# A change to a kernel

A Trainium2 kernel in raw Bass. Each change is traced through the code before it is run; then its result is given, and at the end why.

## The inputs

From the reference program:

~~~python
D_MODEL = 2048
BATCH = 1
SEQ = 256
DEPTH = 1
CHUNK = 64
D_MIX = D_MODEL
NORM_EPS = 1e-6
DSA_WIDTH = D_MIX // 2
DSA_HEAD_DIM = 128
DSA_HEADS = DSA_WIDTH // DSA_HEAD_DIM
IDX_HEADS = 16
IDX_DIM = 64
TOPK_MAX = 256
ROPE_THETA = 10000.0
RWKV_WIDTH = D_MIX - DSA_WIDTH
RWKV_HEAD_DIM = 64
RWKV_HEADS = RWKV_WIDTH // RWKV_HEAD_DIM
DECAY_LORA = 64
AICL_LORA = 64
GATE_LORA = 160
GN_EPS = 64e-5
N_GROUPS = 4
EXPERTS_PER_GROUP = 4
N_EXPERTS = N_GROUPS * EXPERTS_PER_GROUP
TOP_K_IN_GROUP = 2
D_EXPERT = 512
DSA_SPLITS = (DSA_WIDTH, DSA_WIDTH, DSA_WIDTH, IDX_HEADS * IDX_DIM, IDX_DIM, IDX_HEADS)
RWKV_SPLITS = (RWKV_WIDTH, DECAY_LORA, RWKV_WIDTH, RWKV_WIDTH, AICL_LORA, GATE_LORA)
DSA_COLS = sum(DSA_SPLITS)
RWKV_COLS = sum(RWKV_SPLITS)
IN_COLS = DSA_COLS + RWKV_COLS
MIX_WIDTH = D_MODEL // 2
N_BRANCHES = 3
EPS = 1e-6
CHUNK_2 = 128
GM_WIDTH = MIX_WIDTH
GM_GROUP_CH = 128
GM_GROUPS = GM_WIDTH // GM_GROUP_CH
S5_WIDTH = MIX_WIDTH
S5_GROUP_CH = 16
def setup_inputs(seed=0):
    out = dict(first_inputs(seed))
    for name, value in second_inputs(seed + 1).items():
        if name != "x":
            out[name + "_2"] = value
    return out
def setup_inputs(seed=0):
    import zlib
    import numpy as np
    out = dict(_drawn_inputs(seed))
    spreads = {}
    factors = {'q_gain': 6.494,
     'k_gain': 8.0,
     'k_k': 24.227,
     'ln_x_w': 16.124,
     'ln_x_b': 24.054,
     'b_route_group': 8.0,
     'b_route_expert': 29.539,
     'b_gate_2': 7.335,
     'gm_norm_g_2': 43.128,
     's5_lambda_re_2': 64.0,
     's5_lambda_im_2': 50.304,
     's5_log_dt_2': 51.856,
     's5_b_re_2': 64.0,
     's5_b_im_2': 64.0,
     's5_c_re_2': 64.0,
     's5_c_im_2': 64.0,
     's5_b_glu_2': 200.0,
     'g_ffn': 4.439,
     'gm_b_s_2': 19.545,
     's5_w_glu_2': 17.887,
     'norm1_g_2': 4.545,
     's5_d_2': 3.271,
     'norm2_g_2': 8.0}
    for name, (base, spread) in spreads.items():
        noise = np.random.default_rng([zlib.crc32(name.encode()), seed]).standard_normal(out[name].shape)
        drawn = base * np.exp(spread * noise) if base else spread * noise
        out[name] = __import__('jax').numpy.asarray(drawn.astype(out[name].dtype))
    for name, factor in factors.items():
        out[name] = (out[name] * factor).astype(out[name].dtype)
    return out
~~~

## The kernel

This version passes the check below. Parts that the changes do not touch are left out, as marked.

~~~python
from contextlib import ExitStack
import numpy as np
import concourse.bass as bass
from concourse import mybir
F32 = mybir.dt.float32
F32R = mybir.dt.float32r
ALU = mybir.AluOpType
ACT = mybir.ActivationFunctionType
AX_X = mybir.AxisListType.X
P = 128
T = 256
D = 2048
KT = D // P
MIX = D // 2
MT = MIX // P
# ... lines 16 to 24 left out
RING = 4
WORK = 27600
PIECE = 2 * UNIT
BANKS = 4
S5_TILES = 32
NEG = -1.0e30
DECAY = float(np.exp(-0.5))
MOE_UNITS = 12
TILES = 3
def expert_tiles(r):
    return TT if r == 0 else 1
HALF = P // 2
LAST = NG - 1
# ... lines 38 to 42 left out
    for before, x in zip(experts, experts[1:]):
# ... lines 44 to 58 left out
MOE_ORDER = moe_order()
# ... lines 60 to 66 left out
    taken, turned, place, before = [0] * BANKS, 0, {}, {}
# ... lines 68 to 80 left out
    for at, (r, j, w, k) in enumerate(MOE_ORDER):
# ... lines 82 to 85 left out
        if at in TURNED_AT:
            x = TURNED_AT[at]
            before[x] = turned
            tiles(*x, "T")
            turned += expert_tiles(x[0])
    for n in range(4):
        for tt in range(TT):
# ... lines 93 to 99 left out
    first, uses = {}, {}
    for name, n, taken in SECTIONS:
        first[name], uses[name] = u, use
# ... lines 103 to 105 left out
U0, B0, UNITS = offsets()
MOE_SLOTS = (4, 5, 0, 1, 2, 3)
def slot(u):
    return MOE_SLOTS[(u - U0["moe"]) % len(MOE_SLOTS)] if U0["moe"] <= u < U0["p2"] else u % RING
def loads(u):
    n = u - U0["moe"]
    if n < 0:
        return u // RING + 1
    if u < U0["p2"]:
        return n // len(MOE_SLOTS) + 1 + (U0["moe"] // RING if slot(u) < RING else 0)
    moe = U0["p2"] - U0["moe"]
    return u // RING + 1 - moe // RING + moe // len(MOE_SLOTS)
R_HOT, R_GROUP, R_EXPERT, R_ORDER, R_KEY, R_DONE = 7, 8, 13, 20, 25, 53
VEC = {}
# ... lines 120 to 149 left out
    same = lambda n: i // n == j // n
# ... lines 151 to 171 left out
        self.sem, self.number, self.taken = sem, {step: n + 1 for n, step in enumerate(order)}, 0
# ... lines 173 to 178 left out
S5_FIRST, S5_END = 21, 21 + 3 * MT
# ... lines 180 to 225 left out
def build(nc, A, out):
    ctx = ExitStack()
    with ctx:
        def sb(name, shape):
            return ctx.enter_context(nc.sbuf_tensor(name, shape, F32))
        def sem(name):
            return ctx.enter_context(nc.semaphore(name))
        V = sb("V", [P, NV])
        RS = sb("RS", [P, T])
# ... lines 235 to 239 left out
        def split_memory(kind, suffix, pieces):
# ... lines 241 to 243 left out
            with ExitStack() as c:
                return [c.enter_context(nc.sbuf_tensor(n + suffix, shape, kind)) for n, shape in shapes]
        def split_places(kind, suffix, pieces):
# ... lines 247 to 249 left out
            with ExitStack() as c:
                return [c.enter_context(nc.sbuf_tensor(n + suffix, shape, kind)) for n, shape in shapes][6:]
        ring, HT, YT, XT, C, SQ, work = split_memory(F32, "", [WORK])
        ring_r, HT_r, YT_r, XT_r, C_r, SQ_r, *work_r = split_memory(F32R, "_r", [PIECE] * (WORK // PIECE) + [WORK % PIECE])
        _, XG = split_places(F32R, "_tokens", [2 * PIECE, TILES * PIECE])
        PG = ctx.enter_context(nc.psum_tensor("PG", [P, BANKS, 512], F32))
        PX = ctx.enter_context(nc.psum_tensor("PX", [P, 4, 512], F32))
        def con(name):
            return C[:, CON[name][0]:CON[name][1]]
        def vec(name, i=0):
            return V[:, VEC[name][0] + i:VEC[name][0] + i + 1]
        taken = [0]
        def area(n, at=None):
            if at is not None:
                taken[0] = at
            a = work[:, taken[0]:taken[0] + n]
            taken[0] += n
            assert taken[0] <= WORK, taken[0]
            return a
        def cube(a, n):
            return a.rearrange("p (a b) -> p a b", a=n)
        def rounded_floats(at, n):
            assert at % PIECE + n <= PIECE
            return work_r[at // PIECE][:, at % PIECE:at % PIECE + n]
        def rounded(at, n):
            return cube(rounded_floats(at, n * T), n)
# ... lines 276 to 282 stand in the diff
        hid_hi, hid_lo = sem("mlp_hidden_high"), sem("mlp_hidden_low")
        bank_free = [sem(f"bank_free{i}") for i in range(BANKS)]
# ... lines 285 to 306 left out
        g_out, g_hi = (sem("gathered_" + n) for n in ("tokens", "high"))
# ... lines 308 to 311 left out
        y_hi, y_lo = (sem("expert_out_" + n) for n in ("high", "low"))
        s_small = sem("smallest_scalar")
# ... lines 314 to 321 stand in the diff
            "outputs", "outputs_taken", "gelu"))
        pool_chain = sem("pool_chain")
# ... lines 324 to 328 left out
        c_zero, s_yb = sem("s5_zeroed"), sem("glu_out")
        DQ = cube(area(DSA_TILES * T, 0), DSA_TILES)
# ... lines 331 to 340 left out
        MBK = area(4 * T).rearrange("p (h tt a n) -> p h tt a n", h=2, tt=TT, a=2)
        MKK = area(4 * T).rearrange("p (h tt a n) -> p h tt a n", h=2, tt=TT, a=2)
# ... lines 343 to 345 left out
        ZP, ZT = area(P), area(P)
# ... lines 347 to 355 left out
        MSB = cube(area(16 * T), 16)
# ... lines 357 to 368 left out
        xt = XT[:, :, :].rearrange("p a t -> p (a t)")
# ... lines 370 to 380 left out
        H_HI, H_LO = rounded(0, KT), rounded(PIECE, KT)
# ... lines 382 to 407 left out
        S5IN = cube(area(MT * T, 0), MT)
        UV = cube(area(2 * MT * T), 2 * MT)
        QKV = cube(area(3 * MT * T), 3 * MT)
        gates_at = taken[0]
# ... lines 412 to 430 stand in the diff
        GVT = xt[:, 0:2048].rearrange("p (tt n) -> p tt n", tt=TT)
        AVT = xt[:, 2048:4096].rearrange("p (tt n) -> p tt n", tt=TT)
        SPAT = cube(area(MT * P, gates_at + 28 * T), MT)
        SPAT_B = area(MT * P)
        ZS, LN_, SP_, WW = (cube(area(2 * 384), 2) for _ in range(4))
        M_HI = rounded(gates_at, KT)
        HID = cube(area(KT * T, gates_at), KT)
        HID_LO, HID_HI = rounded(gates_at, KT), HT_r
        H2_HI, H2_LO = rounded(gates_at + 2 * KT * T, KT), rounded(gates_at + KT * T, KT)
# ... lines 440 to 452 stand in the diff
            return bank_free[use % BANKS]
        def times_taken(use):
            return use // BANKS + (MOE_TAKEN[use % BANKS] - max(MOE_TAKEN) if use >= B0["p2"] else 0)
        def wait_bank(eng, use, more=0):
            if use >= BANKS:
                eng.wait_ge(free_bank(use), times_taken(use) + more)
        def wait_taken(eng, use, more=0):
# ... lines 460 to 464 left out
        def wait_expert_bank(eng, *key):
            eng.wait_ge(expert_free(*key), B0["moe"] // BANKS + MOE_PLACE[key][1])
        def wait_expert_taken(eng, *key):
            eng.wait_ge(expert_free(*key), B0["moe"] // BANKS + MOE_PLACE[key][1] + 1)
        ADDED = [B0["wo"], None, B0["wo2"], B0["mlp"] + 72 + KT]
        def added(eng, q, n, tt):
            if q == 1:
                wait_expert_taken(eng, "scatter", n, tt)
# ... lines 473 to 479 stand in the diff
            if h % 4 == 2:
                return rounded_floats(WORK - UNIT // 2, UNIT // 2)
# ... lines 482 to 485 left out
        def half_high(act, h):
            u, c = h // 2, slice(h % 2 * (UNIT // 2), (h % 2 + 1) * (UNIT // 2))
            act.wait_ge(slot_full[u % RING], 16 * (u // RING + 1))
            if h >= 4:
                act.wait_ge(unit_done if h % 2 else half_done, u - 1)
            act.activation(high_half(h), ring[:, u % RING, c], ACT.Copy).then_inc(w_hi, 1)
        def half_low(eng, h):
            u, c = h // 2, slice(h % 2 * (UNIT // 2), (h % 2 + 1) * (UNIT // 2))
            eng.wait_ge(w_hi, h + 1)
            eng.tensor_tensor(ring_r[:, u % RING, c], ring[:, u % RING, c], high_half(h).bitcast(F32),
                              ALU.subtract).then_inc(w_lo, 1)
# ... lines 497 to 512 left out
        def split_high(act, u, more=0, first=False):
            act.wait_ge(slot_full[slot(u)], 16 * loads(u) + more * 4)
            if not first:
                act.wait_ge(unit_done, u - 1 - (U0["moe"] + 2 <= u <= U0["p2"]) + more)
            for h in range(2):
                c = slice(h * UNIT // 2, (h + 1) * UNIT // 2)
                act.activation(w_high(u)[:, c], weights(u)[:, c], ACT.Copy).then_inc(w_hi, 1)
        def split_low(dve, u, more=0):
            for h in range(2):
                c = slice(h * UNIT // 2, (h + 1) * UNIT // 2)
                dve.wait_ge(w_hi, 2 * split_count(u) + h + 1 + more * 2)
                dve.tensor_tensor(w_low(u)[:, c], weights(u)[:, c], w_high(u)[:, c].bitcast(F32),
                                  ALU.subtract).then_inc(w_lo, 1)
# ... lines 526 to 533 left out
        def tile_high(act, q, k):
            weight, high, _ = PARTS[q]
# ... lines 536 to 547 left out
        def _(sp):
# ... lines 549 to 563 left out
            for n, (r, j, w, k) in enumerate(MOE_ORDER):
# ... lines 565 to 567 left out
                at = group[r] + (U0["moe"] + j * MOE_UNITS + "GUD".index(w) * 4 + k)
                if n > 1:
                    sp.wait_ge(unit_done, u + 1 - (RING if n < len(MOE_SLOTS) else len(MOE_SLOTS)))
                sp.dma_start(weights(u), A["weights"][bass.ds(at, 1), :, :].rearrange("o p n -> p (o n)")) \
                  .then_inc(slot_full[slot(u)], 16)
# ... lines 573 to 576 left out
                    sp.dma_start(out[tt * P:tt * P + P, n * 512:n * 512 + 512],
                                 OUT[:, tt, n * 512:n * 512 + 512]).then_inc(s_out, 16)
# ... lines 579 to 594 stand in the diff
                down = tiles == 4
                for t in range(1 if down else tiles):
                    if t % 2 == 0:
                        wait_bank(pe, use + t // 2, free)
                        if down:
                            wait_bank(pe, use + 1, free)
                    for n, k in enumerate(order):
                        if t == 0 and n == 0:
                            pe.wait_ge(w_lo, s + 1 if k == 0 else s + 2)
                        elif t == 0 and n == kts // 2:
                            pe.wait_ge(w_lo, s + 2)
                        if before and t == 0:
                            before(k)
                        for t_ in (range(tiles) if down else (t,)):
                            o = PG[:, (use + t_ // 2) % BANKS, (t_ % 2) * T:(t_ % 2) * T + T]
                            c = slice((k * tiles + t_) * P, (k * tiles + t_) * P + P)
                            wh, wl = w_high(u)[:, c], w_low(u)[:, c]
                            pe.matmul(o, wh, high[:, k, :], start=(n == 0 and not (down and t_ % 2)), stop=False,
                                      skip_group_check=True)
                            pe.matmul(o, wh, low[:, k, :], start=False, stop=False, skip_group_check=True)
                            last = pe.matmul(o, wl, high[:, k, :], start=False, stop=(n == kts - 1),
                                             skip_group_check=True)
                last.then_inc(unit_done, 1)
# ... lines 618 to 975 left out
            def expert_in(n, r, j, what, part):
# ... lines 977 to 981 left out
                for kk in range(4):
# ... lines 983 to 986 left out
                    for i in range(expert_tiles(r)):
# ... lines 988 to 990 left out
                        if r == LAST:
                            both = slots(r - 1)[:, k * P:k * P + P]
                            pe.matmul(o, both, wh, start=(k == 0), stop=False, skip_group_check=True)
                            mm = pe.matmul(o[0:HALF, :], both[:, 0:HALF], wl, start=False, stop=(k == KT - 1),
                                           skip_group_check=True)
# ... lines 996 to 1020 left out
            def expert_out(n, r, j, d):
# ... lines 1022 to 1032 left out
                for k in range(4):
# ... lines 1034 to 1036 left out
                    for i in range(expert_tiles(r)):
# ... lines 1038 to 1043 left out
                        first, last = k == 0 and (r == 0 or j == 0), k == 3 and (r == 0 or j == EPG - 1)
                        if r == LAST:
                            pe.matmul(o, HE_BOTH[:, k, :], wh, start=first, stop=False, skip_group_check=True)
                            mm = pe.matmul(o[0:HALF, :], HE_BOTH[:, k, 0:HALF], wl, start=False, stop=last,
                                           skip_group_check=True)
# ... lines 1049 to 1079 left out
                    expert_turn(*TURNED_AT[n])
            for n in range(4):
                scatter(n)
# ... lines 1083 to 1137 stand in the diff
                    for k in range(MT):
                        pe.wait_ge(g_sq, k + 1)
# ... lines 1140 to 1192 left out
            for j in range(4):
                split_unit(U0["glu"] + j, B0["glu"] + j, S5_HI, XT_r[:, MT:KT, :], kts=MT, tiles=2,
                           before=fours("s5", j == 0))
            for n in range(3):
                high, low = ((YA_HI, YA_LO), (YT_r[:, MT:KT, :], YT_r[:, 0:MT, :]), (YC_HI, YC_LO))[n]
                for j in range(8):
                    split_unit(U0["br"] + 8 * n + j, B0["br"] + 8 * n + j, high, low, kts=MT, tiles=2,
                               before=fours(("ya", "yb", "yc")[n], j == 0))
            for n in range(4):
                for part in range(4):
                    tokens_unit(U0["wo2"] + 4 * n + part, B0["wo2"] + TT * n, part, M_HI, HT_r, part == 0, part == 3,
                                before=None if n else lambda k: pe.wait_ge(x_lo, SPLIT_AT["merged"] + k // 4 + 1))
# ... lines 1205 to 1210 left out
            def block_of_hidden(i, first=False):
                u, use = U0["mlp"], B0["mlp"]
                for t in range(KT):
                    split_unit(u + t, use + t, H2_HI, H2_LO, more=i * 32, free=i * 6,
                               before=whole_input if first and t == 0 else None)
                for n in range(4):
                    for part in range(4):
                        tokens_unit(u + KT + 4 * n + part, use + KT + TT * n, part, HID_HI, HID_LO, part == 0,
                                    part == 3, more=i * 32, free=i * 6,
                                    before=None if n else lambda k: pe.wait_ge(hid_lo, i * KT + (k + 1)))
# ... lines 1221 to 1224 left out
        def _(act):
            n_chain = [0]
            def link(ins):
                n_chain[0] += 1
                ins.then_inc(act_chain, 1)
                act.wait_ge(act_chain, n_chain[0])
# ... lines 1231 to 1477 left out
            def after_unit(n):
                r, j, what, part = MOE_ORDER[n]
# ... lines 1480 to 1533 left out
            act.dma_start(S5B, A["s5_b"].rearrange("p (c i n) -> p c i n", c=2, i=S5_TILES)).then_inc(c_par, 16)
            act.dma_start(S5C, A["s5_c"].rearrange("p (c i n) -> p c i n", c=2, i=S5_TILES)).then_inc(c_par, 16)
            split_high(act, U0["p2"] + 1)
            v = lambda name: V[:, VEC[name][0]:VEC[name][1]]
# ... lines 1538 to 1545 stand in the diff
                   .then_inc(free_bank(use), 1)
                if n == 3:
                    act.wait_ge(c_dve, 1)
                    act.activation(S_MAG, S_LR, ACT.Exp)
                    act.activation(S_SIN, S_R, ACT.Sin)
                    act.activation(S_COS, S_R, ACT.Sin, scale=0.5).then_inc(c_act, 1)
                if n == 8:
                    act.wait_ge(c_par, 32)
                    act.wait_ge(c_zero, 1)
                    for c in range(2):
                        for h in range(2):
# ... lines 1557 to 1574 stand in the diff
                        if k >= 4:
                            act.wait_ge(g_sum, k - 3)
                        act.activation(SQ[:, k % 4, :], UV[:, MT + k, :], ACT.Square).then_inc(g_sq, 1)
                elif g == 1:
                    act.wait_ge(g_ms, 1)
                    act.activation(RS[:, :], RS[:, :], ACT.Sqrt).then_inc(g_rt, 1)
                elif g in (3, 4):
                    for q in range(4):
                        act.wait_ge(g_t, 4 * (g - 3) + q + 1)
                        dst = (GVT, AVT)[g - 3]
                        act.activation(dst[:, q // 2, 4 * P * (q % 2):4 * P * (q % 2) + 4 * P], PX[:, q, :],
                                       ACT.Copy).then_inc(g_tt, 1)
# ... lines 1587 to 1681 left out
        def _(dve):
            n_chain = [0]
            def link(ins):
                n_chain[0] += 1
                ins.then_inc(dve_chain, 1)
                dve.wait_ge(dve_chain, n_chain[0])
# ... lines 1688 to 1837 left out
                dve.tensor_tensor(Q_, DT, bc("ident"), ALU.add)
# ... lines 1839 to 2069 left out
                    dve.scalar_tensor_tensor(gathered(k, 1), g[:, 0:TILES - 1, :], vec("g_ffn", k),
                                             gathered(k)[:, 0:TILES - 1, :].bitcast(F32), ALU.mult, ALU.subtract)
                    both = slots(LAST - 1)[:, k * P:k * P + P]
                    dve.scalar_tensor_tensor(both[:, HALF:P], g[:, TILES - 1, 0:HALF], vec("g_ffn", k),
                                             both[:, 0:HALF].bitcast(F32), ALU.mult, ALU.subtract) \
# ... lines 2075 to 2104 left out
            def after_unit(n):
                r, j, what, part = MOE_ORDER[n]
# ... lines 2107 to 2134 left out
                            dve.tensor_tensor(HE_BOTH[:, :, HALF:P], cube(expert_bank(*x, "T", i), 4)[:, :, 0:HALF],
                                              HE_BOTH[:, :, 0:HALF].bitcast(F32), ALU.subtract) \
                               .then_inc(expert_free(*x, "T", i), 1)
                            continue
                        dve.tensor_tensor(HE_LO[x[0] > 0][:, i, :], expert_bank(*x, "T", i),
                                          HE_HI[x[0] > 0][:, i, :].bitcast(F32), ALU.subtract) \
# ... lines 2141 to 2162 left out
            for tt in range(TT):
                dve.tensor_scalar(DIAG[:, tt, :], con("ident"), RT[:, 1, tt:tt + 1], None, ALU.mult).then_inc(s_diag, 1)
# ... lines 2165 to 2167 left out
            def s5_angles():
# ... lines 2169 to 2174 left out
                link(ts(S_N, S_N, -12582912.0, None, ALU.add))
                src = S_TH
                for part in (6.28125, 0.0019350051879882812, 3.019915981956753e-07):
                    link(dve.scalar_tensor_tensor(S_R, S_N, -part, src, ALU.mult, ALU.add))
# ... lines 2179 to 2185 stand in the diff
                dve.wait_ge(c_act, 2)
# ... lines 2187 to 2192 stand in the diff
                link(tt(S_B, v("lam_im"), v("lam_im"), ALU.mult))
                link(tt(S_DEN, S_A, S_B, ALU.add))
                dve.reciprocal(S_DEN, S_DEN)
                tt(S_A, S_ABR, v("lam_re"), ALU.mult)
                link(tt(S_B, S_ABI, v("lam_im"), ALU.mult))
                link(tt(S_KR, S_A, S_B, ALU.add))
                tt(S_A, S_ABI, v("lam_re"), ALU.mult)
                link(tt(S_B, S_ABR, v("lam_im"), ALU.mult))
# ... lines 2201 to 2232 stand in the diff
                tt(x1, bu(1), er, ALU.mult)
                link(tt(t1, bu(0), ei, ALU.mult))
# ... lines 2235 to 2273 stand in the diff
            two = lambda a: a.rearrange("p (o n) -> p o n", o=1).to_broadcast([P, 2, P])
            def gate_event(g):
# ... lines 2276 to 2284 left out
                if g == 2:
                    dve.wait_ge(g_in, 32)
                    dve.tensor_scalar(NEGM, con("up_strict"), -NEG, NEG, ALU.mult, ALU.add)
                    dve.tensor_tensor(SPAT, SPAT, con("up_incl").rearrange("p (o n) -> p o n", o=1)
                                      .to_broadcast([P, MT, P]), ALU.mult).then_inc(g_in, 1)
# ... lines 2290 to 2359 left out
            def block_of_hidden(i, last=False):
                for n in range(2 * KT):
# ... lines 2362 to 2373 left out
                    if n % 4 == 3 and n >= KT:
# ... lines 2375 to 2380 left out
                        if last:
                            if q == 0:
                                dve.wait_ge(s_gfin, 16)
                            for tt in range(TT):
                                added(dve, 3, q, tt)
                                c = slice(q * 512, q * 512 + 512)
                                dve.tensor_tensor(FIN[:, tt, c], residual(tt, q), GFIN[:, c], ALU.mult).then_inc(s_fin, 1)
# ... lines 2388 to 2392 left out
            dve.reciprocal(RT[:, 3, :], RT[:, 3, :]).then_inc(s_diag, 1)
            dve.wait_ge(s_diag, TT + 1)
# ... lines 2395 to 2398 left out
        def _(pool):
            pool.wait_ge(free_bank(DSA_TAKEN), DSA_TAKEN // BANKS + 1)
            for r in range(25):
                pool.wait_ge(a_sq, 1) if r < 9 else pool.wait_ge(a_nrm, r - 8)
                if r >= 4:
# ... lines 2404 to 2414 stand in the diff
                ins.then_inc(pool_chain, 1)
# ... lines 2416 to 2422 stand in the diff
            def square():
                tt(sr, ar, ar, ALU.mult)
                tt(si, ai, ai, ALU.mult)
                link(tt(tmp, ar, ai, ALU.mult))
                tt(ar, sr, si, ALU.subtract)
# ... lines 2428 to 2440 stand in the diff
                    tt(t0, re[:, :, 0:m], wide(ar, m), ALU.mult)
                    link(tt(t1, im[:, :, 0:m], wide(ai, m), ALU.mult))
                    link(tt(re[:, :, m:2 * m], t0, t1, ALU.subtract))
# ... lines 2444 to 2466 stand in the diff
                        ins.then_inc(c_tab, 1)
DSA_COLS = (MIX, MIX, MIX, IDX_HEADS * 64, 64, IDX_HEADS)
# ... lines 2469 to 2476 left out
def lay_out(x):
# ... lines 2478 to 2480 left out
    q, k, v, qi, ki, wi, r, dw, kr, vr, da, dg = (w_in[:, a:b] for a, b in zip(edges[:-1], edges[1:]))
# ... lines 2482 to 2510 left out
    V = np.zeros((P, NV), np.float32)
# ... lines 2512 to 2543 left out
~~~

## The check

Each version is built for the chip and then run in the instruction-level simulator with its race detector on. The run must end, and the outputs must be finite and agree with the reference within bounds. A version can fail by a data race, a semaphore race, a deadlock, NaN or inf, wrong values, a read of memory that it has not written, or a refusal by the build. The simulator fills memory that was never written with NaN and refuses most reads of bytes that still belong to an earlier tile.

## Change 1, to the kernel above

~~~diff
--- before.py
+++ after.py
@@ -276,7 +276,6 @@
         slot_full = [sem(f"slot_full{i}") for i in range(len(MOE_SLOTS))]
         unit_done = sem("unit_done")
         w_hi, w_lo = sem("weights_high"), sem("weights_low")
-        late_lo = sem("late_inputs_low")
         s_spill, s_back = sem("residual_stored"), sem("residual_back")
         x_hi, x_lo = sem("inputs_high"), sem("inputs_low")
         he_hi = sem("expert_hidden_high")
@@ -314,8 +313,8 @@
         s_xtok, s_lgs = sem("tokens_in"), sem("route_logits_taken")
         r_sq, r_ms, r_rt, r_turn, h_hi, h_lo = ([sem(f"residual{q}_{n}") for q in range(4)] for n in (
             "squared", "mean_square", "root", "turned", "high", "low"))
-        s_diag, s_fin, s_gfin, s_whole = (sem(n) for n in (
-            "factors_on_diagonal", "final_weighted", "final_weights_in", "p2_inputs_whole"))
+        s_diag, s_fin, s_gfin = (sem(n) for n in (
+            "factors_on_diagonal", "final_weighted", "final_weights_in"))
         s_scaled = [sem(f"final_scaled{tt}") for tt in range(TT)]
         c_act, c_dve, c_par, c_turn, c_lb, c_cd, c_tab, c_bu, c_x, c_s, c_y, c_yd, c_g = (sem("s5_" + n) for n in (
             "act", "vector", "in", "turned", "turned_taken", "out_matrix", "table", "inputs", "rotated", "states",
@@ -412,19 +411,22 @@
         GT = cube(area(3 * KT * T), 3 * KT)
         W_HI2_AT = taken[0]
         area(UNIT)
-        (S_DT, S_TH, S_LR, S_N, S_R, S_MAG, S_SIN, S_COS, S_ABR, S_ABI, S_DEN, S_KR, S_KI, S_A, S_B) = (
-            area(S5_TILES) for _ in range(15))
+        (S_DT, S_TH, S_LR, S_N, S_R, S_MAG, S_SIN, S_COS, S_ABR, S_ABI, S_DEN, S_KR, S_KI, S_A, S_B,
+         S_LAR, S_MAG2, S_KR2, S_KI2) = (area(S5_TILES) for _ in range(19))
         PW = [area(S5_TILES) for _ in range(5)]
         NEGM = area(P)
         area(0, gates_at)
         LB = area(2 * MT * P).rearrange("p (c b n) -> p c b n", c=2, b=MT)
-        CD = area(2 * S5_TILES * 32).rearrange("p (c i n) -> p c i n", c=2, i=S5_TILES)
-        ROT = area(4 * 4 * T).rearrange("p (b c n) -> p b c n", b=2, c=2)
-        XR = area(2 * 4 * T).rearrange("p (c n) -> p c n", c=2)
-        BBD = XR[:, :, :].rearrange("p c n -> p (c n)").rearrange("p (c i n) -> p c i n", c=2, i=S5_TILES)
-        TR = area(2 * 4 * T).rearrange("p (c n) -> p c n", c=2)
-        S5B = TR[:, 0, :].rearrange("p (c i n) -> p c i n", c=2, i=S5_TILES)
-        S5C = TR[:, 1, :].rearrange("p (c i n) -> p c i n", c=2, i=S5_TILES)
+        by_tile = lambda a: a.rearrange("p (c i n) -> p c i n", c=2, i=S5_TILES)
+        lab, cd, cda, rot, xr, tr = (area(n) for n in (2048, 2048, 2048, 2048, 1024, 1024))
+        LAB = lab.rearrange("p (c b n) -> p c b n", c=2, b=MT)
+        CD, CDA = by_tile(cd), by_tile(cda)
+        ROT = rot.rearrange("p (b c n) -> p b c n", b=2, c=2)
+        BBD, BBD2 = by_tile(lab), by_tile(rot)
+        S5B, S5C = by_tile(xr), by_tile(tr)
+        X_RE, X_IM = xr[:, 0:512], (xr[:, 512:1024], xt[:, 3072:3584])
+        T_RE, T_IM = (tr[:, 0:512], xt[:, 2560:3072]), tr[:, 512:1024]
+        CBT = xt[:, 3840:4096].rearrange("p (b n) -> p b n", b=MT)
         POW = xt[:, 0:2048].rearrange("p (f c i n) -> p f c i n", f=2, c=2, i=S5_TILES)
         PT2 = xt[:, 2048:4096].rearrange("p (c n) -> p c n", c=2)
         PB = PT2[:, :, :].rearrange("p c n -> p (c n)").rearrange("p (c n) -> p c n", c=4)
@@ -440,13 +442,12 @@
         GFIN, FIN = area(D, 0), cube(area(TT * D), TT)
         OUT = yt.rearrange("p (tt n) -> p tt n", tt=TT)
         S5_HI = rounded(4 * MT * T, MT)
-        P2_LO = rounded(4 * MT * T, KT)
         YA_LO, YA_HI = rounded(MT * T, MT), rounded(2 * MT * T, MT)
         YC_LO, YC_HI = rounded(3 * MT * T, MT), rounded(0, MT)
         YB = YT[:, 0:MT, :]
         SQF = SQ[:, :, :].rearrange("p a t -> p (a t)")
         DIAG = RS[:, :].rearrange("p (tt n) -> p tt n", tt=TT)
-        PARTS = [(("g_ffn", H_HI, H_LO)), ("norm1", YT_r, P2_LO), ("norm2", H2_HI, H2_LO)]
+        PARTS = [(("g_ffn", H_HI, H_LO)), ("norm1", YT_r, HT_r), ("norm2", H2_HI, H2_LO)]
         block = ctx.enter_context(nc.Block())
         spill = nc.dram_tensor("residual", (P, TT, D), F32, kind="Internal").ap()
         def free_bank(use):
@@ -473,7 +474,7 @@
             else:
                 wait_taken(eng, ADDED[q] + TT * n + tt)
         def split_count(u):
-            return u if u < U0["p2"] + S5_FIRST else u - (S5_END - S5_FIRST)
+            return u
         def high_half(h):
             if h % 4 < 2:
                 return yt_r[:, h % 4 * (UNIT // 2):(h % 4 + 1) * (UNIT // 2)]
@@ -579,16 +580,6 @@
             sp.wait_ge(s_out, 128)
         @block.tensor
         def _(pe):
-            def unit(u, use, x, kts=KT, tiles=1, full=0, free=0):
-                pe.wait_ge(slot_full[slot(u)], 16 * loads(u) + full)
-                for t in range(tiles):
-                    if t % 2 == 0:
-                        wait_bank(pe, use + t // 2, free)
-                    for k in range(kts):
-                        last = pe.matmul(PG[:, (use + t // 2) % BANKS, (t % 2) * T:(t % 2) * T + T],
-                                         ring[:, u % RING, (k * tiles + t) * P:(k * tiles + t) * P + P],
-                                         x[:, k, :], start=(k == 0), stop=(k == kts - 1))
-                last.then_inc(unit_done, 1)
             def split_unit(u, use, high, low, kts=KT, tiles=1, more=0, free=0, before=None, order=None):
                 s = 2 * split_count(u) + 2 * more
                 order = order or range(kts)
@@ -1083,55 +1074,82 @@
             pe.wait_ge(s_diag, TT)
             for n in range(4):
                 turn(1, n, scaled=True)
+            def s5_turn(n, matrix):
+                pe.wait_ge(c_dve, 2 + n)
+                if n:
+                    pe.wait_ge(c_lb, 4)
+                for q in range(4):
+                    for m in range(4):
+                        b = 4 * (q % 2) + m
+                        mm = pe.transpose(PX[:, q, m * P:m * P + P],
+                                          matrix[:, q // 2, 4 * b:4 * b + 4, :].rearrange("p i n -> p (i n)"),
+                                          con("ident"))
+                mm.then_inc(c_turn, 1)
+            def s5_direct():
+                pe.wait_ge(c_cd, 4)
+                pe.wait_ge(c_lb, 4)
+                for b in range(MT):
+                    for c in range(2):
+                        for i in range(4):
+                            mm = pe.matmul(PX[32 * i:32 * i + 32, 3, 32 * b:32 * b + 32], BBD[:, c, 4 * b + i, :],
+                                           CD[:, c, 4 * b + i, :], start=(c == 0), stop=(c == 1))
+                mm.then_inc(c_turn, 1)
+            def tokens(a, odd):
+                return a.rearrange("p (k o) -> p k o", o=2)[:, :, odd]
             def s5_inputs(b):
-                if b:
-                    pe.wait_ge(c_yd, b)
-                else:
-                    pe.wait_ge(c_lb, 4)
+                if b >= 2:
+                    pe.wait_ge(c_yd, b - 1)
+                if b == 0:
+                    pe.wait_ge(c_lb, 9)
                     wait_taken(pe, B0["p2"] + 7)
-                for i in range(4):
-                    rows = slice(32 * i, 32 * i + 32)
-                    for c in range(2):
-                        mm = pe.matmul(PX[:, i, c * T:c * T + T], LB[rows, c, b, :], S5IN[rows, b, :],
-                                       start=True, stop=True)
+                for c in range(2):
+                    for odd, matrix in ((1, LB), (0, LAB)):
+                        for i in (0, 2, 1, 3):
+                            rows = slice(32 * i, 32 * i + 32)
+                            at = i % 2 * T + c * P
+                            mm = pe.matmul(PX[:, 2 * (b % 2) + i // 2, at:at + P], matrix[rows, c, b, :],
+                                           tokens(S5IN[rows, b, :], odd), start=(odd == 1), stop=(odd == 0),
+                                           skip_group_check=True)
                 mm.then_inc(c_bu, 1)
             def s5_outputs(b):
                 if b == 0:
-                    pe.wait_ge(c_cd, 4)
+                    pe.wait_ge(c_dve, 4)
                 pe.wait_ge(c_s, b + 1)
+                bank = 2 * (b % 2)
                 for i in range(4):
-                    for c in range(2):
-                        s = (TR[:, 0, :], XR[:, 1, :])[c]
-                        mm = pe.matmul(PX[32 * i:32 * i + 32, 0, 0:T], CD[:, c, 4 * b + i, :], s[:, i * T:i * T + T],
-                                       start=(c == 0), stop=(c == 1))
+                    rows = slice(32 * i, 32 * i + 32)
+                    pe.matmul(PX[rows, bank, 0:P], CBT[rows, b, :], tokens(S5IN[rows, b, :], 0), start=True, stop=False,
+                              skip_group_check=True)
+                for c in range(2):
+                    x = (T_RE, X_IM)[c][b % 2]
+                    for i in range(4):
+                        rows = slice(32 * i, 32 * i + 32)
+                        pe.matmul(PX[rows, bank, 1:P], CDA[:, c, 4 * b + i, :], x[:, i * P:i * P + P - 1], start=False,
+                                  stop=(c == 1), skip_group_check=True)
+                for c in range(2):
+                    x = (T_RE, X_IM)[c][b % 2]
+                    for i in range(4):
+                        rows = slice(32 * i, 32 * i + 32)
+                        mm = pe.matmul(PX[rows, bank, P:2 * P], CD[:, c, 4 * b + i, :], x[:, i * P:i * P + P],
+                                       start=(c == 0), stop=(c == 1), skip_group_check=True)
                 mm.then_inc(c_y, 1)
             for n in range(48):
-                if n < S5_FIRST:
-                    split_unit(U0["p2"] + n, B0["p2"] + n, YT_r, P2_LO, before=None if n else
-                               lambda k: pe.wait_ge(h_lo[1], k + 1))
-                elif n >= S5_END:
-                    split_unit(U0["p2"] + n, B0["p2"] + n, YT_r, HT_r, before=None if n > S5_END else
-                               lambda k: pe.wait_ge(late_lo, k // 4 + 1) if k % 4 == 0 else None)
-                else:
-                    if n == S5_FIRST:
-                        pe.wait_ge(s_whole, 4)
-                    unit(U0["p2"] + n, B0["p2"] + n, HT)
-                if n == S5_FIRST - 2:
-                    pe.wait_ge(c_dve, 2)
-                    for q in range(4):
-                        for m in range(4):
-                            b = 4 * (q % 2) + m
-                            mm = pe.transpose(PX[:, q, m * P:m * P + P],
-                                              BBD[:, q // 2, 4 * b:4 * b + 4, :].rearrange("p i n -> p (i n)"),
-                                              con("ident"))
-                    mm.then_inc(c_turn, 1)
+                split_unit(U0["p2"] + n, B0["p2"] + n, YT_r, HT_r, before=None if n else
+                           lambda k: pe.wait_ge(h_lo[1], k + 1))
+                if n == 12:
+                    s5_turn(0, BBD)
+                if n == 14:
+                    s5_direct()
+                if n == 15:
+                    pe.wait_ge(c_lb, 5)
+                    s5_turn(1, BBD2)
                 if n == S5_FIRST - 1:
                     s5_inputs(0)
-                if S5_FIRST <= n < S5_END and (n - S5_FIRST) % 3 == 2:
-                    b = (n - S5_FIRST) // 3
-                    s5_outputs(b)
-                    if b + 1 < MT:
-                        s5_inputs(b + 1)
+                b, part = (n - S5_FIRST) // 3, (n - S5_FIRST) % 3
+                if S5_FIRST + 3 <= n <= S5_END and part == 0:
+                    s5_outputs(b - 1)
+                if S5_FIRST <= n < S5_END - 3 and part == 2:
+                    s5_inputs(b + 1)
             def gate_event(g):
                 if g == 1:
                     pe.wait_ge(c_yd, MT)
@@ -1538,8 +1556,7 @@
             act.activation(S_DT, v("log_dt"), ACT.Exp).then_inc(c_act, 1)
             for n in range(48):
                 u, use = U0["p2"] + n, B0["p2"] + n
-                if n + 2 < S5_FIRST or n >= S5_END:
-                    split_high(act, u + 2)
+                split_high(act, u + 2)
                 act.wait_ge(unit_done, u + 1)
                 dst = S5IN[:, n, :] if n < 8 else UV[:, n - 8, :] if n < 24 else QKV[:, n - 24, :]
                 act.activation(dst, PG[:, use % BANKS, 0:T], ACT.Gelu_apprx_tanh if 8 <= n < 24 else ACT.Copy) \
@@ -1557,18 +1574,18 @@
                             act.activation(CD[64 * h:64 * h + 64, c, :, 16 * h:16 * h + 16],
                                            S5C[64 * h:64 * h + 64, c, :, :], ACT.Copy,
                                            scale=(1.0, -1.0)[c]).then_inc(c_cd, 1)
-                if n == S5_FIRST - 2:
-                    act.wait_ge(c_turn, 1)
+                if n in (12, 15):
+                    act.wait_ge(c_turn, 1 if n == 12 else 3)
                     for q in range(4):
-                        act.activation(LB[:, q // 2, 4 * (q % 2):4 * (q % 2) + 4, :],
+                        act.activation((LB if n == 12 else LAB)[:, q // 2, 4 * (q % 2):4 * (q % 2) + 4, :],
                                        PX[:, q, :].rearrange("p (m n) -> p m n", m=4), ACT.Copy).then_inc(c_lb, 1)
-                if S5_FIRST <= n < S5_END and (n - S5_FIRST) % 3 == 2:
-                    b = (n - S5_FIRST) // 3
+                if n == 14:
+                    act.wait_ge(c_turn, 2)
+                    act.activation(CBT, PX[:, 3, 0:T].rearrange("p (b n) -> p b n", b=MT), ACT.Copy).then_inc(c_lb, 1)
+                b = (n - S5_FIRST - 5) // 3
+                if b >= 0 and (n - S5_FIRST) % 3 == 2:
                     act.wait_ge(c_yd, b + 1)
                     act.activation(S5IN[:, b, :], S5IN[:, b, :], ACT.Gelu_apprx_tanh).then_inc(c_g, 1)
-                if n == S5_END - 2:
-                    for m in (0, 1):
-                        split_high(act, U0["p2"] + S5_END + m, first=True)
             def gate_event(g):
                 if g == 0:
                     for k in range(MT):
@@ -2179,7 +2196,9 @@
                     src = S_R
                 ts(S_R, S_R, 3.1415925, -3.1415925, ALU.min, ALU.max).then_inc(c_dve, 1)
                 dve.memset(CD, 0.0)
-                dve.memset(BBD, 0.0).then_inc(c_zero, 1)
+                dve.memset(CDA, 0.0)
+                dve.memset(BBD, 0.0)
+                dve.memset(BBD2, 0.0).then_inc(c_zero, 1)
             def s5_factors():
                 v = lambda name: V[:, VEC[name][0]:VEC[name][1]]
                 tt, ts = dve.tensor_tensor, dve.tensor_scalar
@@ -2187,6 +2206,8 @@
                 link(tt(S_COS, S_COS, S_COS, ALU.mult))
                 link(ts(S_COS, S_COS, -2.0, 1.0, ALU.mult, ALU.add))
                 tt(S_ABR, S_MAG, S_COS, ALU.mult)
+                tt(S_LAR, S_MAG, S_COS, ALU.mult)
+                tt(S_MAG2, S_MAG, S_MAG, ALU.mult)
                 link(tt(S_ABI, S_MAG, S_SIN, ALU.mult))
                 ts(S_ABR, S_ABR, -1.0, None, ALU.add)
                 tt(S_A, v("lam_re"), v("lam_re"), ALU.mult)
@@ -2201,32 +2222,59 @@
                 link(tt(S_KI, S_A, S_B, ALU.subtract))
                 tt(S_KR, S_KR, S_DEN, ALU.mult)
                 link(tt(S_KI, S_KI, S_DEN, ALU.mult))
-            def s5_input_matrix():
+                tt(S_A, S_KR, S_LAR, ALU.mult)
+                link(tt(S_B, S_KI, S_ABI, ALU.mult))
+                link(tt(S_KR2, S_A, S_B, ALU.subtract))
+                tt(S_A, S_KR, S_ABI, ALU.mult)
+                link(tt(S_B, S_KI, S_LAR, ALU.mult))
+                link(tt(S_KI2, S_A, S_B, ALU.add))
+            def s5_input_matrix(kr, ki, matrix):
                 tt = dve.tensor_tensor
                 dve.wait_ge(c_par, 32)
                 dve.wait_ge(c_zero, 1)
                 wide = lambda a: a.rearrange("p (i o) -> p i o", o=1).to_broadcast([P, S5_TILES, 16])
                 a4 = lambda n: PB[:, n, :].rearrange("p (i n) -> p i n", i=S5_TILES)
                 br, bi = S5B[:, 0, :, :], S5B[:, 1, :, :]
-                tt(a4(0), br, wide(S_KR), ALU.mult)
-                tt(a4(1), bi, wide(S_KI), ALU.mult)
-                tt(a4(2), bi, wide(S_KR), ALU.mult)
-                link(tt(a4(3), br, wide(S_KI), ALU.mult))
+                tt(a4(0), br, wide(kr), ALU.mult)
+                tt(a4(1), bi, wide(ki), ALU.mult)
+                tt(a4(2), bi, wide(kr), ALU.mult)
+                link(tt(a4(3), br, wide(ki), ALU.mult))
                 for h in range(2):
                     hs, cs = slice(64 * h, 64 * h + 64), slice(16 * h, 16 * h + 16)
-                    tt(BBD[hs, 0, :, cs], a4(0)[hs], a4(1)[hs], ALU.subtract)
-                    ins = tt(BBD[hs, 1, :, cs], a4(2)[hs], a4(3)[hs], ALU.add)
+                    tt(matrix[hs, 0, :, cs], a4(0)[hs], a4(1)[hs], ALU.subtract)
+                    ins = tt(matrix[hs, 1, :, cs], a4(2)[hs], a4(3)[hs], ALU.add)
                 ins.then_inc(c_dve, 1)
+            def s5_output_matrix():
+                tt = dve.tensor_tensor
+                wide = lambda a: a.rearrange("p (i o) -> p i o", o=1).to_broadcast([P, S5_TILES, 16])
+                a4 = lambda n: PB[:, n, :].rearrange("p (i n) -> p i n", i=S5_TILES)
+                cr, ci = S5C[:, 0, :, :], S5C[:, 1, :, :]
+                tt(a4(0), cr, wide(S_LAR), ALU.mult)
+                tt(a4(1), ci, wide(S_ABI), ALU.mult)
+                tt(a4(2), cr, wide(S_ABI), ALU.mult)
+                link(tt(a4(3), ci, wide(S_LAR), ALU.mult))
+                for h in range(2):
+                    hs, cs = slice(64 * h, 64 * h + 64), slice(16 * h, 16 * h + 16)
+                    tt(CDA[hs, 0, :, cs], a4(0)[hs], a4(1)[hs], ALU.subtract)
+                    ins = dve.scalar_tensor_tensor(CDA[hs, 1, :, cs], a4(2)[hs], -1.0, a4(3)[hs], ALU.mult, ALU.subtract)
+                ins.then_inc(c_dve, 1)
+            def s5_out(b):
+                dve.wait_ge(c_y, b + 1)
+                x = S5IN[:, b, :].rearrange("p (k o) -> p o k", o=2)
+                y = PX[:, 2 * (b % 2), 0:T].rearrange("p (o k) -> p o k", o=2)
+                dve.scalar_tensor_tensor(x, x, vec("s5_d", b), y, ALU.mult, ALU.add).then_inc(c_yd, 1)
             def s5_scan(b):
                 tt = dve.tensor_tensor
+                first = U0["p2"] + S5_FIRST + 3 * b
                 w = lambda a: a.rearrange("p (i t) -> p i t", i=4)
-                bu = lambda c: PX[:, :, c * T:c * T + T]
+                bu = lambda c: PX[:, 2 * (b % 2):2 * (b % 2) + 2, :].rearrange("p a n -> p (a n)") \
+                    .rearrange("p (i c k) -> p i c k", i=4, c=2)[:, :, c, :]
                 er, ei = w(ROT[:, b % 2, 0, :]), w(ROT[:, b % 2, 1, :])
-                x0, x1, t0, t1 = w(XR[:, 0, :]), w(XR[:, 1, :]), w(TR[:, 0, :]), w(TR[:, 1, :])
+                x0, x1, t0, t1 = w(X_RE), w(X_IM[b % 2]), w(T_RE[b % 2]), w(T_IM)
+                split_low(dve, first + 1)
                 dve.wait_ge(c_bu, b + 1)
                 dve.wait_ge(c_tab, b + 1)
                 if b == 0:
-                    dve.wait_ge(c_lb, 4)
                     dve.wait_ge(c_cd, 4)
                 tt(x0, bu(0), er, ALU.mult)
                 tt(t0, bu(1), ei, ALU.mult)
@@ -2235,39 +2283,43 @@
                 tt(x0, x0, t0, ALU.add)
                 tt(x1, x1, t1, ALU.subtract).then_inc(c_x, 1)
                 dve.wait_ge(c_x, b + 1)
-                for i in range(4):
-                    mag = S_MAG[:, 4 * b + i:4 * b + i + 1].to_broadcast([P, T])
-                    for x in (x0, x1):
-                        ins = dve.tensor_tensor_scan(x[:, i, :], mag, x[:, i, :], 0.0, ALU.mult, ALU.add)
-                link(ins)
+                def scans(tiles):
+                    for i in tiles:
+                        mag = S_MAG2[:, 4 * b + i:4 * b + i + 1].to_broadcast([P, P])
+                        for x in (x0, x1):
+                            ins = dve.tensor_tensor_scan(x[:, i, :], mag, x[:, i, :], 0.0, ALU.mult, ALU.add)
+                    return ins
+                scans((0, 1))
+                split_low(dve, first + 2)
+                if b:
+                    s5_out(b - 1)
+                link(scans((2, 3)))
                 tt(t0, x0, er, ALU.mult)
                 link(tt(t1, x1, ei, ALU.mult))
-                link(tt(t0, t0, t1, ALU.subtract))
-                tt(t1, x0, ei, ALU.mult)
+                split_low(dve, first + 3)
+                tt(t0, t0, t1, ALU.subtract)
                 link(tt(x1, x1, er, ALU.mult))
+                link(tt(t1, x0, ei, ALU.mult))
                 tt(x1, x1, t1, ALU.add).then_inc(c_s, 1)
-                if b == MT - 1:
-                    for m in (0, 1):
-                        split_low(dve, U0["p2"] + S5_END + m)
-                dve.wait_ge(c_y, b + 1)
-                dve.scalar_tensor_tensor(S5IN[:, b, :], S5IN[:, b, :], vec("s5_d", b), PX[:, 0, 0:T], ALU.mult,
-                                         ALU.add).then_inc(c_yd, 1)
             dve.wait_ge(s_spill, 64)
-            for n in range(S5_FIRST - 2):
+            for n in range(S5_FIRST - 1):
                 split_low(dve, U0["p2"] + n + 2)
                 if n == 1:
                     s5_angles()
                 if n == 5:
                     s5_factors()
-                if n == 9:
-                    s5_input_matrix()
+                if n == 6:
+                    s5_input_matrix(S_KR, S_KI, BBD)
+                if n == 7:
+                    dve.wait_ge(c_dve, 2)
+                    s5_input_matrix(S_KR2, S_KI2, BBD2)
+                if n == 8:
+                    dve.wait_ge(c_dve, 3)
+                    s5_output_matrix()
             for b in range(MT):
                 s5_scan(b)
-            dve.wait_ge(unit_done, U0["p2"] + S5_END)
-            for q in range(4):
-                c = slice(4 * q, 4 * q + 4)
-                dve.tensor_tensor(HT_r[:, c, :], HT[:, c, :], YT_r[:, c, :].bitcast(F32),
-                                  ALU.subtract).then_inc(late_lo, 1)
+            split_low(dve, U0["p2"] + S5_END + 1)
+            s5_out(MT - 1)
             for n in range(S5_END, 48):
                 split_low(dve, U0["p2"] + n + 2)
             diag = lambda a: a.rearrange("p (b n) -> p b n", b=3)[:, 0:3:2, :]
@@ -2404,11 +2456,6 @@
                     pool.wait_ge(a_rope, r - 3)
                 pool.tensor_tensor(ROPE_C[:, r % 4, :], DQ[:, r, :], con("cos64" if r < 9 else "cos128"),
                                    ALU.mult).then_inc(a_cos, 1)
-            for q in range(4):
-                c = slice(4 * q, 4 * q + 4)
-                pool.wait_ge(h_lo[1], 4 * q + 4)
-                pool.tensor_tensor(HT[:, c, :], YT_r[:, c, :].bitcast(F32), P2_LO[:, c, :].bitcast(F32),
-                                   ALU.add).then_inc(s_whole, 1)
             n_chain = [0]
             def link(ins):
                 n_chain[0] += 1
@@ -2416,7 +2463,7 @@
                 pool.wait_ge(pool_chain, n_chain[0])
             tt = pool.tensor_tensor
             pool.wait_ge(s_spill, 64)
-            pool.wait_ge(c_dve, 2)
+            pool.wait_ge(c_dve, 4)
             ar, ai, sr, si, tmp = PW
             p2 = [POW[:, f, c, :, :] for f in range(2) for c in range(2)]
             wide = lambda a, n: a.rearrange("p (i o) -> p i o", o=1).to_broadcast([P, S5_TILES, n])
@@ -2428,13 +2475,14 @@
                 link(tt(ai, tmp, tmp, ALU.add))
             link(pool.tensor_copy(ar, S_COS))
             link(pool.tensor_copy(ai, S_SIN))
+            square()
             for f in range(2):
                 re, im = POW[:, f, 0, :, :], POW[:, f, 1, :, :]
                 pool.memset(re[:, :, 0:1], 1.0)
                 link(pool.memset(im[:, :, 0:1], 0.0))
                 pool.tensor_copy(re[:, :, 1:2], ar.rearrange("p (i o) -> p i o", o=1))
                 link(pool.tensor_copy(im[:, :, 1:2], ai.rearrange("p (i o) -> p i o", o=1)))
-                for m in (2, 4, 8):
+                for m in (2, 4) if f else (2, 4, 8):
                     square()
                     t0 = PT2[:, 0, 0:S5_TILES * m].rearrange("p (i n) -> p i n", i=S5_TILES)
                     t1 = PT2[:, 1, 0:S5_TILES * m].rearrange("p (i n) -> p i n", i=S5_TILES)
@@ -2444,23 +2492,25 @@
                     tt(t0, re[:, :, 0:m], wide(ai, m), ALU.mult)
                     link(tt(t1, im[:, :, 0:m], wide(ar, m), ALU.mult))
                     link(tt(im[:, :, m:2 * m], t0, t1, ALU.add))
-                square()
+                if f == 0:
+                    square()
+            pool.wait_ge(c_turn, 3)
             for b in range(MT):
                 if b:
                     pool.wait_ge(c_tab, b)
                 for c in range(2):
                     for i in range(4):
                         i_ = 4 * b + i
-                        J = lambda k: POW[:, 0, k, i_, :].rearrange("p (o n) -> p o n", o=1).to_broadcast([P, 16, 16])
-                        F = lambda k: POW[:, 1, k, i_, :].rearrange("p (n o) -> p n o", o=1).to_broadcast([P, 16, 16])
-                        o = lambda a: a[:, i * T:i * T + T].rearrange("p (c j) -> p c j", c=16)
+                        J = lambda k: POW[:, 0, k, i_, :].rearrange("p (o n) -> p o n", o=1).to_broadcast([P, 8, 16])
+                        F = lambda k: POW[:, 1, k, i_, 0:8].rearrange("p (n o) -> p n o", o=1).to_broadcast([P, 8, 16])
+                        o = lambda a: a[:, i * P:i * P + P].rearrange("p (c j) -> p c j", c=8)
                         if b >= 2 and c == 0 and i == 0:
                             pool.wait_ge(c_s, b - 1)
                         tt(o(ROT[:, b % 2, c, :]), J(0), F(c), ALU.mult)
                         ins = tt(o(PT2[:, 0, :]), J(1), F(1 - c), ALU.mult)
                     link(ins)
                     r = ROT[:, b % 2, c, :]
-                    ins = tt(r, r, PT2[:, 0, :], ALU.subtract if c == 0 else ALU.add)
+                    ins = tt(r, r, PT2[:, 0, 0:512], ALU.subtract if c == 0 else ALU.add)
                     if c == 0:
                         link(ins)
                     else:
~~~

### Trace

1. The hunks, in order.
 - Removed: `late_lo`, `s_whole`, `P2_LO`, the plain `unit`, and the pool rebuild of HT. `norm1` now writes its low part to `HT_r`.
 - Layout: four new S_ vectors. After LB the work area holds lab, cd, cda, rot, xr, tr. CBT, X_IM[1] and T_RE[1] lie in xt.
 - `split_count` returns u, so all 48 p2 units are split.
 - PE: `s5_turn` at n 12 and 15, `s5_direct` at 14, new `s5_inputs`/`s5_outputs` on PX banks 2*(b%2) and +1, new trip conditions.
 - ACT: LB, CBT and LAB copies (c_lb 4, 5, 9), with the gelu of S5IN at n = 26, 29 .. 47.
 - DVE: λB and Cλ matrices, scans over 128 steps with S_MAG2, and `s5_out` one trip later.
 - Pool: waits c_dve 4 and c_turn 3. Its table has 128 steps at the doubled angle.

2. Does the layout fit? gates_at is 48*256 = 12288. LB ends at 14336, lab at 16384, cd at 18432, cda at 20480, rot at 22528, xr at 23552 and tr at 24576, which is exactly W_HI2_AT. The tail is 26624 + 19*32 + 5*32 + 128 = 27520 floats, under WORK 27600. S5B and S5C stay at 22528 and 23552, so their DMA targets have not moved. The holder of 16384..20480 before the DVE memsets is in left-out lines; DVE waits `s_spill, 64` first.

3. Is the algebra right? Odd states obey X_m = λ²X_{m-1} + B u(2m+1) + λB u(2m). LB meets odd tokens and LAB meets even ones. KR2/KI2 are the product of K and λ. CDA[1] = -(cr*ABI) - ci*LAR, the negated imaginary part. Even outputs are CBT on u(2m) plus CDA on X_{m-1}, written to columns 1:P from `x[:, i * P:i * P + P - 1]`. The table squares once first, f=0 fills 16 powers, then a^16 with m in (2, 4) fills 8, so 8*16 = 128. The mathematics holds.

4. Do matrix reads and overwrites of lab and rot collide? BBD is read by s5_turn(0) and s5_direct; ACT writes LAB after `c_turn, 3`, later on PE's in-order stream. Pool writes ROT over BBD2 only after `pool.wait_ge(c_turn, 3)`. CBT at xt 3840:4096 overlaps PB[3]. ACT writes it after unit 14 is done, which needs w_lo from DVE's n=12 trip, issued after the n=8 output matrix on a strict FIFO. Pool's scratch is 2048..2560 in the table loop, and its earlier t1 (from 3072) ends before c_tab 1, so T_RE[1] and X_IM[1] are free of it.

5. Do the semaphore counts close? c_dve goes 1 (angles), 2, 3, 4. s5_turn(n) waits 2+n, and s5_outputs(0) and pool wait 4. c_turn goes 1, 2, 3, and ACT waits 1, 2, 3 at n 12, 14, 15. c_lb reaches 4, 5, 9, and s5_inputs(0) waits 9.
 Lows: the DVE loop covers units 2..21, and scan 0 gives 22, 23, 24 before its c_s. PE reaches s5_outputs(0) after unit 24. Middle trip b=3: first 30, lows 31, 32, 33; PE runs outputs(3) after unit 33. Last trip b=7: lows 43, 44, 45, then 46, then s5_out(7) waits c_y 8 from PE after n=45. No cycle shows.

6. Are the doubled scan buffers reused safely? scan(b+2) writes X_IM[b%2] and T_RE[b%2]. scan(b+1) contains s5_out(b), which waits `c_y, b + 1`, PE's last read. PX banks for inputs(b+2) wait c_yd b+1, incremented by s5_out(b). `s5_out` takes one PSUM input on VectorE, which is legal.

7. Do the start flags in `s5_inputs` give the sum? For b = 0, c = 0 the loop is
 `for odd, matrix in ((1, LB), (0, LAB)): for i in (0, 2, 1, 3):` with `at = i % 2 * T + c * P`, bank `2 * (b % 2) + i // 2`, `start=(odd == 1)`.
 The outputs cover all 128 partitions. The trips:
 - odd, i=0: bank 0, columns 0:128, start. Bits set there.
 - odd, i=2: bank 1, columns 0:128, start.
 - odd, i=1: bank 0, columns 256:384, start.
 - odd, i=3: bank 1, columns 256:384, start.
 - even, i=0: bank 0, columns 0:128, start False.
 The Trainium skill (PSUM, Partial Sum Buffer) states that a starting matmul clears the written bits of the whole 2 KiB bank on every quadrant it writes, keeping the data, and that a later matmul without it overwrites where the bit is clear. The i=1 start therefore clears the bits of columns 0:128, and the even i=0 matmul replaces B u(2m+1) with λB u(2m). i=2 suffers the same from i=3. Tiles i=1 and i=3 start last in their bank, so they add correctly.

8. Does anything re-establish the lost term? For c=1 the same order runs at columns 128:256 and 384:512, so i=0 and i=2 lose it again. `skip_group_check=True` silences the group check. DVE's `bu(c)` reads all four i views straight from PX. Half of the state tiles in every block b receive only the even-token input. `split_unit` guards this very case with `start=(n == 0 and not (down and t_ % 2))`; nothing similar stands here.

9. Does `s5_outputs` share the flaw? Per quadrant i in one bank, columns 0:P start, then CDA adds in 1:P for c = 0 and 1 with bits still set. Only then does the P:2P group start, when the even group is finished. Each i is another quadrant, so starts do not cross. `s5_direct` also opens and closes each quadrant's pair before the next b. Both are sound.

10. Is there a bank conflict in step 7's writes? Row tiles i=0 and i=1 both write bank 0, with i=2 issued between. The skill's tensor page says tiles of different row groups overlap, and its PSUM page says different row tiles on one bank × quadrant can collide. All are TensorE instructions on one in-order stream, with matmuls completing in program order. Whether the check's detector flags this is not shown by the printed lines; it remains a possibility for a bank race.

11. Weighing. The lost odd-token term is certain on every schedule. It is finite, because the overwritten region holds valid products, and it lies in tiles 0 and 2 of each block. A row-tile bank race would come earlier if the detector models it, but is less certain. No deadlock or unwritten read was found. The forecast is wrong values.

Verdict before the run: it gives wrong values (chance of passing: 7 in 100).

### Result

The version failed with a data race.

~~~text
PsumBankConflict: PSUM bank conflict (core 0): PE WRITE(PX) and the earlier PE WRITE(PX) both use PSUM bank 4, partitions 0-31, and nothing orders them: the earlier instruction is PE instruction #8551 and engine PE is only synchronized with PE instructions through #8454. PSUM collision: two Tensor Engine matmuls from different row tiles (stationary operands at SBUF partitions 0 and 32, tiling mode 32x128) write the same PSUM bank quadrant (partitions 0-127 and 0-127) without ordering. The PE array runs different row tiles of one tiling mode concurrently; on trn2 this is NRT error 1004 (PSUM_COLLISION) at 4 or more fp32 columns per matmul and silently wrong sums at 1-2 columns.
Prior Instruction I-11726 :  PE Matmult wait:S[bank_free3]>=45 out=[dt.float32@PX_set:[[2048, 128], [1, 128]]] in=[dt.float32@work0_set+1:[[27600, 32], [2, 128]], dt.float32@work0_set+12288:[[27600, 32], [1, 128]]] start_tensor_calc=True stop_tensor_calc=False tile_size=(32, 128) tile_position=(0, 0) 
Current Instruction I-11728 :  PE Matmult out=[dt.float32@PX_set+256:[[2048, 128], [1, 128]]] in=[dt.float32@work0_set+883201:[[27600, 32], [2, 128]], dt.float32@work0_set+895488:[[27600, 32], [1, 128]]] start_tensor_calc=True stop_tensor_calc=False tile_size=(32, 128) tile_position=(32, 0) 
~~~

## Trying a fix

Step 10 named this hazard: `s5_inputs` sends row tiles i=0 (prior, column 0) and i=1 (current, column 256) to bank 4, PX's bank 0, with only queue order. Step 7's lost term sits in the same loop. A completion wait between closed groups cures both.

~~~diff
--- before.py
+++ after.py
@@ -1103,13 +1103,16 @@
                     pe.wait_ge(c_lb, 9)
                     wait_taken(pe, B0["p2"] + 7)
-                for c in range(2):
-                    for odd, matrix in ((1, LB), (0, LAB)):
-                        for i in (0, 2, 1, 3):
+                for half in range(2):
+                    if half:
+                        pe.wait_ge(c_bu, 2 * b + 1)
+                    for c in range(2):
+                        for i in (half, half + 2):
                             rows = slice(32 * i, 32 * i + 32)
-                            at = i % 2 * T + c * P
-                            mm = pe.matmul(PX[:, 2 * (b % 2) + i // 2, at:at + P], matrix[rows, c, b, :],
-                                           tokens(S5IN[rows, b, :], odd), start=(odd == 1), stop=(odd == 0),
-                                           skip_group_check=True)
-                mm.then_inc(c_bu, 1)
+                            at = half * T + c * P
+                            for odd, matrix in ((1, LB), (0, LAB)):
+                                mm = pe.matmul(PX[:, 2 * (b % 2) + i // 2, at:at + P], matrix[rows, c, b, :],
+                                               tokens(S5IN[rows, b, :], odd), start=(odd == 1), stop=(odd == 0),
+                                               skip_group_check=True)
+                    mm.then_inc(c_bu, 1)
             def s5_outputs(b):
                 if b == 0:
@@ -2273,5 +2276,5 @@
                 x0, x1, t0, t1 = w(X_RE), w(X_IM[b % 2]), w(T_RE[b % 2]), w(T_IM)
                 split_low(dve, first + 1)
-                dve.wait_ge(c_bu, b + 1)
+                dve.wait_ge(c_bu, 2 * b + 2)
                 dve.wait_ge(c_tab, b + 1)
                 if b == 0:
~~~

Tiles 0 and 2 finish in separate banks before the wait at 2b+1 lets tiles 1 and 3 enter them. Each odd start is followed at once by its even addition, so no start clears an open group. DVE now waits for 2b+2, both halves. The new wait needs only earlier PE work. The chief risk is a second conflict, perhaps where `s5_outputs` follows 32-row CBT tiles with 128-row CDA tiles, or a hidden buffer race. Chance of passing: 74 in 100.

The patched version failed with a data race.

~~~text
RaceCondition: Single-core race (core 0)
WRITE(work0) without proper synchronization with prior op READ(work0) which is DVE instruction #1639, but this WRITE is only synchronized with DVE instructions through #1638.
Prior Instruction I-27792 : DVE TensorTensor wait:S[dve_chain]>=226 out=[dt.float32@work0_set+23040:[[27600, 128], [1, 512]]] in=[dt.float32@work0_set+23040:[[27600, 128], [1, 512]], dt.float32@work0_set+24064:[[27600, 128], [1, 512]]] op=AluOpType.add  update:S[s5_states]++1
Current Instruction I-27802 : DVE TensorTensor out=[dt.float32@work0_set+24064:[[27600, 128], [1, 512]]] in=[dt.float32@PX_set+1024:[[2048, 128], [256, 4], [1, 128]], dt.float32@work0_set+22016:[[27600, 128], [1, 512]]] op=AluOpType.mult  update:S[dve_chain]++1
~~~

### A second try, on top of the first

The run gets past the PE conflict, so the first fault is gone and another that it hid now shows. `tr` starts at 23552, so 24064 is `T_IM`; 23040 is `X_IM[0]`. DVE #1639 is scan 0's final `tt(x1, x1, t1, ALU.add)`, which reads `T_IM` and raises `c_s`. The current write, from PX offset 1024 (bank 2) and `ROT` at 22016, is scan 1's `link(tt(t1, bu(0), ei, ALU.mult))`. DVE has waited only through #1638. Before the change, the wait on `c_y` at the end of each scan covered that read. Moving it into `s5_out(b - 1)`, after these writes, exposed the single `T_IM`. DVE must therefore wait for `c_s` to reach b before scan b writes it. The other unsuffixed buffer, `X_RE`, has its last read covered by a link, and the doubled buffers by later `c_y` waits.

~~~diff
--- before.py
+++ after.py
@@ -2278,4 +2278,6 @@
                 dve.wait_ge(c_bu, 2 * b + 2)
                 dve.wait_ge(c_tab, b + 1)
+                if b:
+                    dve.wait_ge(c_s, b)
                 if b == 0:
                     dve.wait_ge(c_cd, 4)
~~~

Scan b now waits for the previous scan's final read, at exactly count b, before writing `T_IM`. The awaited increment comes from an earlier DVE instruction, so no cycle arises and no count changes. Within a scan, each other reuse of `t1` follows a link or `c_x`. Remaining risks are the mixed tile shapes of `s5_outputs`, likely not yet reached in this run, and left-out loads into the memory of the scan buffers. Chance of passing: 77 in 100.

The patched version passed the check.

The pass confirms that the halves, the doubled `c_bu` counts and the `c_s` wait together meet the check. The patched version was not run on a chip. The completion wait cures the bank fault; the lost term was mended by the new loop order in the same edit, not by the wait, and was not tested apart. Tiles 0 and 2 no longer overlap tiles 1 and 3 of a block, while the double buffering stays. The left-out loads named as a risk were a guess.

## Why change 1 failed

The Trainium skill's PSUM page gives the deciding rule: different row tiles of one tiling mode may not write one bank × quadrant without a wait or an explicit drain, even at disjoint columns. Before the change, `PX[:, i, c * T:c * T + T]` gave each row tile its own bank. A chip would be harmed: that page measured error 1004 at 4 or more fp32 columns per matmul, and here there are 128.

The second fault's rule, as the check applies it to VectorE compute, is that a write over bytes which an earlier instruction of the same engine reads needs a wait that covers that read or an explicit drain. That the unordered write harms a chip is not shown.

The trace in hindsight. Step 10 had the pair and took in-order completion as possible protection, although the page it cites lists different row tiles on one bank × quadrant among the collisions. Step 11 then ranked the race below the lost term, yet the check meets it at the third matmul of `s5_inputs(0)`, before any value is compared.

Step 6 asked only about the doubled buffers and PX. `T_IM` stays single, and the `c_y` wait that had closed each scan now comes after the next scan's first writes; the second message is about that.

Step 7's fault follows from the zero-region rule, but no run showed its effect.

To carry over. When a change packs outputs of several 32-row matmul tiles into fewer PSUM banks, check that no two row tiles of one tiling mode write one bank × quadrant without a wait or an explicit drain between them, whatever the columns. Check also that no start falls inside another open group there. When a wait moves later in a loop, list every buffer that it guarded, the ones left single above all.
